# A change to a kernel

A Trainium2 kernel in Tile. Each change is traced through the code before it is run; then its result is given, and at the end why.

## The inputs

From the reference program:

~~~python
D_MODEL = 2048
BATCH = 1
SEQ = 256
DEPTH = 1
GRID_W = 64
CTX_LEN = 256
GLA_HEADS = 8
GLA_DK = 64
GLA_DV = 128
GLA_RANK = 16
GLA_TAU = 16.0
GLA_CHUNK = 64
DIFF_HEADS = 8
DIFF_DQK = 64
DIFF_DV = 128
D_FF = 5632
CONV_W = 3
Q_BLOCK = 128
ROPE_THETA = 10000.0
EPS = 1e-6
GLA_QK = GLA_HEADS * GLA_DK
GLA_V = GLA_HEADS * GLA_DV
DIFF_QK = DIFF_HEADS * 2 * DIFF_DQK
DIFF_V = DIFF_HEADS * DIFF_DV
IN_SIZES = [GLA_QK, GLA_QK, GLA_V, GLA_V, GLA_RANK, GLA_RANK, DIFF_QK, DIFF_QK, DIFF_V]
D_IN = sum(IN_SIZES)
IN_OFFSETS = [int(v) for v in np.cumsum(IN_SIZES)[:-1]]
kernel_name = "hybrid_gla_diffattn_convffn_dit_block"
~~~

The reference program's inputs, by name, type and shape:

~~~text
x: float32 [1, 256, 2048]
c: float32 [1, 2048]
ctx: float32 [1, 256, 2048]
c_ctx: float32 [2048]
w_ada: float32 [1, 2048, 12288]
b_ada: float32 [1, 12288]
norm1_w: float32 [1, 2048]
w_in: float32 [1, 2048, 6176]
w_a_up_f: float32 [1, 16, 512]
b_a_f: float32 [1, 512]
w_a_up_b: float32 [1, 16, 512]
b_a_b: float32 [1, 512]
gla_onorm_w: float32 [1, 128]
diff_qnorm_w: float32 [1, 64]
diff_knorm_w: float32 [1, 64]
lambda_q1: float32 [1, 64]
lambda_k1: float32 [1, 64]
lambda_q2: float32 [1, 64]
lambda_k2: float32 [1, 64]
diff_onorm_w: float32 [1, 128]
w_proj_gla: float32 [1, 1024, 2048]
w_proj_diff: float32 [1, 1024, 2048]
w_gate: float32 [1, 2048, 4096]
b_gate: float32 [1, 4096]
w_out: float32 [1, 2048, 2048]
norm2_w: float32 [1, 2048]
w_up: float32 [1, 2048, 11264]
conv_w: float32 [1, 3, 11264]
conv_b: float32 [1, 11264]
w_down: float32 [1, 5632, 2048]
~~~

## The kernel

This version passes the check below. Parts that the changes do not touch are left out, as marked.

~~~python
import math
from contextlib import ExitStack
import numpy as np
import concourse.bass as bass
import concourse.tile as tile
from concourse import mybir
F32 = mybir.dt.float32
F32R = mybir.dt.float32r
BF16 = mybir.dt.bfloat16
U8 = mybir.dt.uint8
AF = mybir.ActivationFunctionType
ALU = mybir.AluOpType
AX = mybir.AxisListType
PSUM = bass.MemoryType.PSUM
P = 128
D = 2048
T = 256
KT = D // P
HEADS = 8
DK = 64
DV = 128
RANK = 16
NPAIR = HEADS // 2
FF = 5632
FT = FF // P
GRID_W = 64
EPS = 1e-6
LAM_INIT = 0.8 - 0.6 * math.exp(-0.3 * 0)
GQ, GK, GV, GR, GA, DQ, DKO, DVO = 0, 512, 1024, 2048, 3072, 3104, 4128, 5152
LEVELS = [64, 32, 16, 8, 4, 2, 1]
C0 = 480
CR = (HEADS * DV - C0) // 2
NGK = 2
PSH2 = 4
SWW = 32 + C0 + (NGK + 1) * P
UPS = 6
CONVS = 7
SLOTS = 12
EARLY_ADA = 4, 14
GATE_ADA = [0.25] * 4 + [0.5] * 16 + [1] * 12
NRM = [(0, 0)] * 2 + [(j, j + 1) for j in range(12)] + [(12, 14), (14, 16)]
_VEC = {}
_o = 0
for _n, _w in [("b_ada", 96), ("norm1", 16), ("norm2", 16), ("ba", 8), ("gonorm", 1), ("qnorm", 1),
               ("knorm", 1), ("donorm", 1), ("b_gate", 32), ("lam", 256), ("conv_w", 3 * 2 * FT),
               ("conv_b", 2 * FT)]:
    _VEC[_n] = (_o, _w)
    _o += _w
NVEC = _o
NV1 = _VEC["lam"][0]
def _cols(w, cols):
    k = w.shape[0]
    return np.ascontiguousarray(w[:, cols].reshape(k // P, P, -1).transpose(1, 0, 2))
def _tiles(w, starts):
    k = w.shape[0]
    return np.ascontiguousarray(
        np.stack([w[:, s:s + P].reshape(k // P, P, P).transpose(1, 0, 2) for s in starts]))
def _vec_tiles(v):
    return v.reshape(-1, P).T
def _lay_out(i):
    a = {}
    x, ctx = np.asarray(i["x"])[0], np.asarray(i["ctx"])[0]
    w_ada = np.asarray(i["w_ada"])[0]
    w_in = np.asarray(i["w_in"])[0]
    a["xl"], a["xc"] = [np.ascontiguousarray(v.T.reshape(KT, P, T).transpose(1, 0, 2)) for v in (x, ctx)]
    c2 = np.stack([np.asarray(i["c"])[0], np.asarray(i["c_ctx"])])
    a["ccol"] = np.ascontiguousarray(c2.reshape(2, KT, P).transpose(2, 1, 0))
    g1 = w_ada[:, :2 * D].reshape(KT, P, 2, KT, P)
    a["w_ad1"] = np.ascontiguousarray(g1.transpose(3, 1, 0, 2, 4).reshape(KT, P, 2 * D))
    a["w_ada"] = np.ascontiguousarray(w_ada[:, 2 * D:].T.reshape(64, P, D))
    sweep = list(range(GA, GA + 32)) + list(range(GV, GV + C0)) + list(range(GK, GK + NGK * P)) + list(range(DKO, DKO + P))
    a["w_sw"] = np.ascontiguousarray(w_in[:, sweep].reshape(KT, P, SWW))
    v1 = [w_in[:, GV + C0 + CR * j:GV + C0 + CR * (j + 1)] for j in range(2)]
    a["w_gv"] = np.ascontiguousarray(np.stack([w.reshape(8, 2, P, CR).transpose(0, 2, 1, 3) for w in v1]))
    v2 = [w_in[:, DVO + 512 * j:DVO + 512 * (j + 1)] for j in range(2)]
    a["w_dv"] = np.ascontiguousarray(np.stack([w.reshape(8, 2, P, 512).transpose(0, 2, 1, 3) for w in v2]))
    starts = ([GK + P * j for j in range(NGK, 4)] + [GQ + P * j for j in range(4)] + [DKO + P * j for j in range(1, 8)]
              + [DQ + P * j for j in range(8)] + [GR + P * j for j in range(8)])
    a["w_in"] = _tiles(w_in, starts)
    a["w_gate"] = _tiles(np.asarray(i["w_gate"])[0], range(0, 2 * D, P))
    pg, pd = np.asarray(i["w_proj_gla"])[0], np.asarray(i["w_proj_diff"])[0]
    a["w_proj"] = _tiles(np.concatenate([pg, pd], axis=0), range(0, D, P))
    a["w_out"] = _tiles(np.asarray(i["w_out"])[0], range(0, D, P))
    w_up = np.asarray(i["w_up"])[0]
    order = [s for j in range(FT) for s in (j * P, FF + j * P)]
    first = np.concatenate([w_up[:, s:s + P] for s in order[:UPS]], axis=1)
    a["w_up0"] = np.ascontiguousarray(first.reshape(KT, P, UPS * P))
    a["w_up"] = _tiles(w_up, order[UPS:])
    a["w_down"] = _tiles(np.asarray(i["w_down"])[0], range(0, D, P))
    wf, wb = np.asarray(i["w_a_up_f"])[0], np.asarray(i["w_a_up_b"])[0]
    wa = np.zeros((32, NPAIR, 2, P), wf.dtype)
    wa[:RANK, :, 0] = wf.reshape(RANK, NPAIR, P)
    wa[RANK:, :, 1] = wb.reshape(RANK, NPAIR, P)
    a["w_a"] = np.tile(wa, (3, 1, 1, 1))
    vec = {
        "b_ada": _vec_tiles(np.asarray(i["b_ada"])[0]),
        "norm1": _vec_tiles(np.asarray(i["norm1_w"])[0]),
        "norm2": _vec_tiles(np.asarray(i["norm2_w"])[0]),
        "ba": np.concatenate([_vec_tiles(np.asarray(i["b_a_f"])[0]), _vec_tiles(np.asarray(i["b_a_b"])[0])], axis=1),
        "gonorm": np.asarray(i["gla_onorm_w"])[0][:, None],
        "qnorm": np.tile(np.asarray(i["diff_qnorm_w"])[0], 2)[:, None],
        "knorm": np.tile(np.asarray(i["diff_knorm_w"])[0], 2)[:, None],
        "donorm": np.asarray(i["diff_onorm_w"])[0][:, None],
        "b_gate": _vec_tiles(np.asarray(i["b_gate"])[0]),
        "conv_w": np.asarray(i["conv_w"])[0].reshape(3, 2 * FT, P).transpose(2, 0, 1).reshape(P, -1),
        "conv_b": _vec_tiles(np.asarray(i["conv_b"])[0]),
        "lam": np.tile(np.concatenate([np.asarray(i[n])[0] for n in
                                       ("lambda_q1", "lambda_k1", "lambda_q2", "lambda_k2")])[None], (P, 1)),
    }
    a["vec"] = np.ascontiguousarray(np.concatenate([vec[n] for n in _VEC], axis=1))
    assert a["vec"].shape == (P, NVEC)
    pos = np.arange(T)
    inv = np.float32(10000.0) ** (-np.arange(16, dtype=np.float32) / 16)
    ang_r = (pos // GRID_W).astype(np.float32)[:, None] * inv
    ang_c = (pos % GRID_W).astype(np.float32)[:, None] * inv
    ang = np.concatenate([ang_r, ang_r, ang_c, ang_c], axis=1).T.astype(np.float64)
    sign = np.tile(np.repeat([-1.0, 1.0], 16), 2)[:, None]
    cos, sin = np.cos(ang), np.sin(ang) * sign
    rope = np.stack([np.tile(cos, (2, 1)), np.tile(sin, (2, 1))], axis=1)
    a["rope"] = np.ascontiguousarray(rope.astype(np.float32))
    half = np.arange(P) // 64
    a["ident"] = np.eye(P, dtype=np.float32)
    t = np.arange(P)
    masks = [((t[:, None] // (2 * m)) == (t[None] // (2 * m))) & ((t[:, None] // m) != (t[None] // m))
             for m in LEVELS] + [half[:, None] == half[None]]
    a["masks"] = np.ascontiguousarray(np.stack(masks, axis=1).astype(np.float32))
    return a
def layer_kernel(tc, I, out):
    nc = tc.nc
    V, S, G, PE = nc.vector, nc.scalar, nc.gpsimd, nc.tensor
    es = ExitStack()
    with es:
        cp = es.enter_context(tc.tile_pool(name="const", bufs=1))
        st = es.enter_context(tc.tile_pool(name="stream", bufs=1))
        hp = es.enter_context(tc.tile_pool(name="acts", bufs=1))
        ps = es.enter_context(tc.tile_pool(name="psum", bufs=1, space=PSUM))
        def acc_bank(name):
            return ps.tile([P, 512], F32, tag="acc", bufs=4, name=name)
        def aux_bank(name, j=0):
            return ps.tile([P, 512], F32, tag=f"aux{j}", bufs=2, name=name)
        ccol = cp.tile([P, KT, 2], F32, name="ccol")
        ident = cp.tile([P, P], F32, name="ident")
        bones = cp.tile([P, P], F32R, name="bones")
        ones = cp.tile([P, P], F32R, name="ones")
        vec = cp.tile([P, NVEC], F32, name="vec")
        masks = cp.tile([P, len(LEVELS), P], U8, name="masks")
        V.memset(ones.bitcast(F32), 1.0)
        epsb = cp.tile([P, 1], F32, name="epsb")
        V.memset(epsb, EPS)
        def vcol(name, j=0, n=1):
            o = _VEC[name][0] + j
            return vec[:, o:o + n]
        def after(later, earlier):
            tc.add_manual_dep(later.ins, earlier.ins.name,
                              mybir.DependencyInfo(mybir.DependencyClass.NoSync, mybir.DependencyReason.DATA),
                              reason="activation table order")
        def act_table(name, earlier):
            t = S.preload_act_table_set(name)
            for e in earlier:
                after(t, e)
            return t
        splits = [0, 0]
        copied = [None, None]
        chain = []
        pin = [False]
        later, latest = [], []
        def flush(work=later):
            for step in [work.pop(0) for _ in range(len(work))]:
                step()
        def split(raw, n, lows=None):
            hi = st.tile([P, 512], F32R, tag="hi", bufs=4, name="whi")
            lo = st.tile([P, 512], F32R, tag="lo", bufs=4, name="wlo")
            copied[0] = S.copy(hi[:, :n], raw)
            if pin[0]:
                tc.keep_in_program_order(copied[0])
            splits[0] += 1
            e = G if splits[1] and splits[0] % splits[1] == 0 else V
            def low():
                i = e.tensor_tensor(lo[:, :n], raw, hi[:, :n].bitcast(F32), op=ALU.subtract)
                if pin[0]:
                    tc.keep_in_program_order(i)
                if e is V:
                    copied[1] = i
            if lows is None:
                low()
            else:
                lows.append(low)
            return hi, lo
        def fetch(src, n):
            raw = st.tile([P, 1024], F32, tag="raw", bufs=4, name="wraw")
            nc.sync.dma_start(raw[:, :n], src)
            return raw
        def split_act(hi, lo, x):
            S.copy(hi, x)
            V.tensor_tensor(lo, x, hi.bitcast(F32), op=ALU.subtract)
        TURN = "h0 l0 h1 l1 h2 l2 h3 l3".split()
        ENDED = "h0 l0 h1 l1 h2 l2 l3 h3".split()
        SHIFTED = "h0 h1 l0 h2 l1 h3 l2 l3".split()
        def col_tile(src, acts, b, orders=None):
            nk = src.shape[1]
            nq = nk // 4
            tied = orders is not None
            orders = orders or [TURN] * (nq - 1) + [ENDED]
            for k0 in range(0, nk, 8):
                kn = min(8, nk - k0)
                if k0:
                    flush()
                raw = fetch(src[:, k0:k0 + kn, :].rearrange("p a b -> p (a b)"), kn * P)
                for kk in range(0, kn, 4):
                    whi, wlo = split(raw[:, kk * P:(kk + 4) * P], 4 * P)
                    order = orders[(k0 + kk) // 4]
                    for which in order:
                        j = int(which[1])
                        k = k0 + kk + j
                        sl = slice(j * P, (j + 1) * P)
                        first, last = k == 0 and which == "h0", k >= nk - 4 and which == order[-1]
                        if which[0] == "h":
                            i = PE.matmul(b.rearrange("p (a b) -> p a b", a=2), whi[:, sl], acts[k], start=first, stop=last)
                        else:
                            i = PE.matmul(b[:, T:], wlo[:, sl], acts[k][:, 1, :], start=False, stop=last)
                        if tied:
                            if chain:
                                after(i, chain[0])
                            chain[:] = [i]
                    if k0 and not kk:
                        flush(latest)
        def added(dst, b):
            S.copy(dst, b[:, :T])
            return V.tensor_tensor(dst, b[:, T:], dst, op=ALU.add)
        def row_tile(o, k, whi, wlo, sl, hi, lo, ts, first, last):
            PE.matmul(o, hi[k][:, ts], whi[:, sl], start=first, stop=False)
            PE.matmul(o, lo[k][:, ts], whi[:, sl], start=False, stop=False)
            return PE.matmul(o, hi[k][:, ts], wlo[:, sl], start=False, stop=last)
        def rsqrt_parts(y, t, ss, n, table=None):
            i = S.activation(y, ss, AF.Ln, scale=1.0 / n, bias=epsb)
            if table is not None:
                after(i, table)
            exps.append(S.activation(y, y, AF.Exp, scale=-0.5))
            S.activation(t, y, AF.Square)
            V.scalar_tensor_tensor(t, ss, n * EPS, t, op0=ALU.add, op1=ALU.mult)
        def rsqrt(y, t, ss, n, table=None):
            rsqrt_parts(y, t, ss, n, table)
            V.scalar_tensor_tensor(y, t, -3.0 * n, y, op0=ALU.add, op1=ALU.mult)
        def normed_by(dst, src, w, y, t, n):
            V.scalar_tensor_tensor(dst, src, w, y, op0=ALU.mult, op1=ALU.mult)
            V.scalar_tensor_tensor(dst, t, -3.0 * n, dst, op0=ALU.add, op1=ALU.mult)
        exps = []
        A, B, C = [], [], []
        (hl, ll), (hc, lc) = H = ([], []), ([], [])
        def spare(k, j, name):
            return hp.tile([P, 512], F32, tag=f"{'ac'[j]}{k}", name=name)
        def both_tile(b, k, whi, wlo, sl, first, last):
            for j, (hi, lo) in enumerate(H):
                o = b[:, j * T:(j + 1) * T]
                PE.matmul(o, whi[:, sl], hi[k], start=first and j == 0, stop=False)
                PE.matmul(o, whi[:, sl], lo[k], start=False, stop=False)
                i = PE.matmul(o, wlo[:, sl], hi[k], start=False, stop=last and j == 1)
            return i
        cb = cp.tile([P, D], F32, name="cb")
        def ordered_dma(dst, src):
            tc.keep_in_program_order(nc.sync.dma_start(dst, src))
        ada2 = cp.tile([P, 64, 2], F32, name="ada2")
        adav = cp.tile([P, 64], F32, name="adav")
        ada_at, ada_due, ada_raw, ada_pool = [0], [EARLY_ADA[1] - EARLY_ADA[0]], [], [st, 2]
        def ada_load():
            j, q = divmod(ada_at[0], 2)
            raw = ada_pool[0].tile([P, 1024], F32, tag="araw", bufs=ada_pool[1], name="araw")
            tc.keep_in_program_order(nc.sync.dma_start(raw, I["w_ada"][j, :, q * 1024:(q + 1) * 1024]))
            ada_raw.append((raw, j, q))
            ada_at[0] += 1
        def ada_dot():
            raw, j, q = ada_raw.pop(0)
            i = V.tensor_tensor_reduce(raw, raw, cb[:, q * 1024:(q + 1) * 1024], 1.0, 0.0, op0=ALU.mult,
                                       op1=ALU.add, accum_out=ada2[:, j, q:q + 1])
            if pin[0]:
                tc.keep_in_program_order(i)
            elif copied[1] is not None:
                after(i, copied[1])
        with tc.tile_pool(name="first", bufs=1) as p1:
            kept = tc.keep_in_program_order
            def pinned(*args, **kw):
                return kept(PE.matmul(*args, **kw))
            ccol_s = p1.tile([P, KT, 32], F32, name="ccol_s")
            sel = p1.tile([P, 2], F32, name="sel")
# ... lines 285 to 287 left out
            X = [[p1.tile([P, 1024], F32, tag="x", bufs=8, name="x") for j in range(4)] for s in range(2)]
            def load_x(s):
                for j in range(4):
                    ordered_dma(X[s][j], I[("xl", "xc")[s]][:, j * 4:j * 4 + 4, :].rearrange("p a b -> p (a b)"))
            def x_tile(s, k):
                return X[s][k // 4][:, k % 4 * T:(k % 4 + 1) * T]
            ada, raws1 = {}, {}
            def load_ada(k):
                ada[k] = [p1.tile([P, 1024], F32, tag="ada", bufs=SLOTS, name="ada") for q in range(4)]
                for q in range(4):
                    ordered_dma(ada[k][q], I["w_ad1"][k, :, q * 1024:(q + 1) * 1024])
            def load_sweep(k):
                raws1[k] = st.tile([P, 1024], F32, tag="raw", bufs=4, name="wraw")
                parts = [(0, SWW)] if k < KT - 1 else [(0, 32 + C0), (32 + C0, SWW)]
                for a, b in parts:
                    ordered_dma(raws1[k][:, a:b], I["w_sw"][k, :, a:b])
# ... lines 304 to 309 left out
            def load(k):
                if k < KT:
                    load_sweep(k)
                    load_ada(k)
            V.memset(ccol_s, 0.0)
            silus = [kept(S.activation(ccol_s[:, :, :2], ccol, AF.Silu))]
            after(silus[0], act_table("silu_and_others", []))
            logs = kept(act_table("natural_log_exp_and_others", silus))
            V.tensor_reduce(sel, ident.rearrange("p (a b) -> p b a", a=4)[:, :2, :], axis=AX.X, op=ALU.add)
            b1 = p1.tile([P, KT], F32, name="b1")
            nw1 = p1.tile([P, KT], F32, name="nw1")
            G.tensor_scalar(b1, vcol("b_ada", 16, 16), 1.0, None, op0=ALU.add)
            G.tensor_scalar(nw1, vcol("norm1", 0, 16), -0.5 / D, None, op0=ALU.mult)
            sweep = [acc_bank(f"sweep{j}") for j in range(4)] + [aux_bank(f"sweep{j}", 1 - j // 6) for j in range(4, 7)]
            ab = aux_bank("ab")
            z1 = p1.tile([P, 512], F32, name="z1")
            def cond_row(q, b):
                for u in range(4):
                    pinned(b[:, u * P:(u + 1) * P], ccol_s[:, 4 * q + u, 0:1].to_broadcast([P, P]), ident,
                           start=True, stop=True)
            def squares(s, j, us=(0, 1)):
                for u in us:
                    sq = squared[s][j][u] = spare(2 * j + u, s, "sq")
                    x = X[s][j][:, u * 512:(u + 1) * 512]
                    if j < 3 or u == 0:
                        kept(S.activation(sq, x, AF.Square))
                    else:
                        kept(V.tensor_tensor(sq, x, x, op=ALU.mult))
            def added_squares(s, j):
                sq = squared[s][j]
                kept(V.tensor_tensor(sq[0], sq[0], sq[1], op=ALU.add))
                kept(V.tensor_tensor(sq[0][:, :T], sq[0][:, :T], sq[0][:, T:], op=ALU.add))
            squared = [[[None] * 2 for j in range(4)] for s in range(2)]
            def summed_squares(s, j, o, first, last, n):
                parts = [q[:, h * T:(h + 1) * T] for q in squared[s][j] for h in range(2)][:n]
                for i, p in enumerate(parts):
                    pinned(o, ones.bitcast(F32), p, start=first and i == 0, stop=last and i == n - 1)
            def root(s, o):
                z, t = z1[:, s * T:(s + 1) * T], p1.tile([P, T], F32, tag="zt", bufs=2, name="zt")
                kept(S.activation(z, o, AF.Ln, scale=1.0 / D, bias=epsb))
                kept(S.activation(z, z, AF.Exp, scale=-0.5))
                kept(S.activation(t, z, AF.Square))
                kept(V.scalar_tensor_tensor(t, o, D * EPS, t, op0=ALU.add, op1=ALU.mult))
                kept(V.scalar_tensor_tensor(z, t, -3.0 * D, z, op0=ALU.add, op1=ALU.mult))
            def ada_rows(k):
                w = ada.pop(k)
                for kk in range(KT):
                    j = 32 * (kk % 4)
                    pinned(ab[j:j + 32, :T], ccol_s[:, kk, :], w[kk // 4][:, kk % 4 * T:(kk % 4 + 1) * T],
                           start=kk < 4, stop=kk >= KT - 4, tile_position=(0, j))
                row = p1.tile([P, T], F32, tag="row", bufs=2, name="row")
                kept(S.copy(row, ab[:, :T]))
                return row
            def ada_cols(k, row):
                o = ab[:, T + 4 * (k % 2):][:, :4]
                m = p1.tile([P, 2, 2], F32, tag="shsc", bufs=2, name="shsc")
                for u in range(2):
                    pinned(o[:, 2 * u:2 * u + 2], row[:, u * P:(u + 1) * P], sel, start=True, stop=True)
                kept(V.tensor_scalar(m[:, 1], o[:, 2:4], b1[:, k:k + 1], nw1[:, k:k + 1], op0=ALU.add, op1=ALU.mult))
                kept(V.tensor_scalar(m[:, 0], o[:, 0:2], vcol("b_ada", k), None, op0=ALU.add))
                return m
            def stage(k, m, streams=(0, 1), lows=()):
                for s in streams:
                    Y, n, (hi, lo) = (A, B)[s], "ac"[s], H[s]
                    Y.append(hp.tile([P, 2, T], F32R, tag=f"{n}{k}", name=f"{n}{k}"))
# ... lines 375 to 388 left out
            def sweep_splits(k, lows=None):
                n = 32 + C0
                raw = raws1.pop(k)
                return split(raw[:, :n], n, lows), split(raw[:, n:SWW], SWW - n, lows)
            def sweep_row(k, w, t):
                n = 32 + C0
                hi, lo = H[t // 2]
                ts = slice(t % 2 * P, (t % 2 + 1) * P)
                o = sweep[t][:, :n]
                pinned(o, hi[k][:, ts], w[0][:, :n], start=k == 0, stop=False)
                pinned(o, hi[k][:, ts], w[1][:, :n], start=False, stop=False)
                pinned(o, lo[k][:, ts], w[0][:, :n], start=False, stop=k == KT - 1)
            def sweep_col(k, w, g, streams=(0, 1)):
                sl = slice(g * P, (g + 1) * P)
                for s in streams:
                    hi, lo = H[s]
                    o = sweep[4 + g][:, s * T:(s + 1) * T]
                    pinned(o, w[0][:, sl], hi[k], start=k == 0 and s == 0, stop=False)
                    pinned(o, w[1][:, sl], hi[k], start=False, stop=False)
                    pinned(o, w[0][:, sl], lo[k], start=False, stop=k == KT - 1 and s == 1)
            pin[0] = True
            ss = sweep[4][:, :T], sweep[2][:, :T]
            rows = sweep[0], sweep[5], sweep[3], sweep[3]
            def cond_copy(q, copy):
                kept(copy(cb[:, q * 512:(q + 1) * 512], rows[q]))
# ... lines 414 to 476 left out
        p2 = r2.enter_context(tc.tile_pool(name="mix", bufs=1))
        rope = p2.tile([P, 2, T], F32, name="rope")
        oy = [p2.tile([P, 2 * T + 4], F32, tag=f"oy{p}", name=f"oy{p}")[:, :2 * T] for p in range(NPAIR)]
        gr = [p2.tile([P, 2 * T + 4], F32, tag=f"gr{p}", name=f"gr{p}")[:, :2 * T] for p in range(NPAIR)]
        dk = [p2.tile([P, 2 * T + 4], F32, tag=f"dk{h}", name=f"dk{h}")[:, :2 * T] for h in range(HEADS)]
        def norm_tiles():
            return [tp.tile([P, 512], F32, tag=t, name=t) for t in ("nraw", "nsq", "hny")]
        def sums(o, m, sq, halves):
            n = sq.shape[1]
            hi, lo = halves
            i = PE.matmul(o, m, lo[:, :n], start=True, stop=False)
            after(PE.matmul(o, m, hi[:, :n], start=False, stop=True), i)
        def heads_norm(b, wname, done, o, sq, y):
            n = o.shape[1]
            if n == T:
# ... lines 492 to 496 left out
            def parts():
                halves = split(sq, n)
                def rest():
                    s = acc_bank("hss")
                    sums(s[:, :n], bones, sq, halves)
                    rsqrt_parts(y, sq, s[:, :n], DK)
                    normed_by(o, o, wname, y, sq, DK)
                    done(o)
                latest.append(rest)
            later.append(parts)
        def onormed(pool, dst, ob, w, halves=None, copy=V.tensor_copy, places=None):
            raw, sq, y = places or [pool.tile([P, T], F32, tag=t, name=t) for t in ("oraw", "osq", "ony")]
            S.activation(sq, ob[:, :T], AF.Square)
            copy(raw, ob[:, :T])
            s = aux_bank("oss")
            if halves is None:
                PE.matmul(s[:, :T], ones.bitcast(F32), sq, start=True, stop=True)
            else:
                split_act(*halves, sq)
                sums(s[:, :T], ones, sq, halves)
            rsqrt_parts(y, sq, s[:, :T], DV)
            normed_by(dst, raw, w, y, sq, DV)
        SHUF = [(j + 16) % 32 for j in range(32)]
        def roped(pool, dst, src, bufs=1):
            t = pool.tile([P, T], F32, tag="rt", bufs=bufs, name="rt")
            V.stream_shuffle(t, src, SHUF)
            G.tensor_tensor(t, t, rope[:, 1, :], op=ALU.mult)
            G.tensor_tensor(dst, src, rope[:, 0, :], op=ALU.mult)
            V.tensor_tensor(dst, dst, t, op=ALU.add)
        nwt = cp.tile([P, 4], F32, name="nwt")
# ... lines 527 to 529 left out
        def ada_next(n):
            ada_due[0] += n
            while ada_at[0] < min(128, int(ada_due[0])):
                if len(ada_raw) == ada_pool[1]:
                    ada_dot()
                ada_load()
        def ada_buffers(pool, n):
            while ada_raw:
                ada_dot()
            ada_pool[:] = pool, n
        def ada_done(j0):
            assert ada_at[0] >= 2 * (j0 + 16)
            while ada_at[0] - len(ada_raw) < 2 * (j0 + 16):
                ada_dot()
            sl = slice(j0, j0 + 16)
            V.tensor_tensor(adav[:, sl], ada2[:, sl, 0], ada2[:, sl, 1], op=ALU.add)
            V.tensor_tensor(adav[:, sl], adav[:, sl], vcol("b_ada", 32 + j0, 16), op=ALU.add)
        tp = r2.enter_context(tc.tile_pool(name="ntmp", bufs=1))
        with tc.tile_pool(name="gla", bufs=1) as pg:
            gv = pg.tile([P, 4, HEADS * DV], F32, name="gv")
            gaT = pg.tile([96, 4 * P], F32R, name="gaT")
            onec = ones[:, 0:1].bitcast(F32).to_broadcast([P, T])
            nba = pg.tile([P, 8], F32, name="nba")
            G.tensor_scalar(nba, vcol("ba", 0, 8), -1.0, None, op0=ALU.mult)
            qk = {}
            def gv_chunk(j):
# ... lines 556 to 567 left out
                for t in range(4):
                    (V.tensor_copy if t % 2 else S.copy)(gv[:, t, o:o + CR], banks[t][:, :CR])
            def q_tile(p, bank=acc_bank):
                ada_next(0.5)
                b = bank("gq")
                col_tile(I["w_in"][4 - NGK + p], A, b)
                S.activation(qk[p][:, 0, :], b[:, :T], AF.Copy, scale=DK ** -0.5)
                V.scalar_tensor_tensor(qk[p][:, 0, :], b[:, T:], DK ** -0.5, qk[p][:, 0, :], op0=ALU.mult, op1=ALU.add)
            def k_tile(p):
                ada_next(1)
                qk[p] = pg.tile([P, 3, T], F32, tag="qk", bufs=2, name="qk")
                b = acc_bank("gk")
                col_tile2(I["w_in"][p - NGK], b)
                S.copy(qk[p][:, 1:3, :].rearrange("p a b -> p (a b)"), b)
            def col_tile2(src, b):
                for k0 in range(0, KT, 8):
                    if k0:
                        flush()
                    raw = fetch(src[:, k0:k0 + 8, :].rearrange("p a b -> p (a b)"), 1024)
                    for kk in range(8):
                        if kk % 4 == 0:
                            whi, wlo = split(raw[:, kk * P:(kk + 4) * P], 512)
                        k = k0 + kk
                        both_tile(b, k, whi, wlo, slice(kk % 4 * P, (kk % 4 + 1) * P), k == 0, k == KT - 1)
                        if k0 and kk == 3:
                            flush(latest)
            def dk_tile(h):
                ada_next(0.5)
                b = acc_bank("dk")
                col_tile2(I["w_in"][7 - NGK + h], b)
                dk_done(h, b)
            def gr_tile(h):
                ada_next(0.25)
                b = acc_bank("gr")
                col_tile(I["w_in"][23 - NGK + h], A, b)
                added(gr[h // 2][:, h % 2 * T:(h % 2 + 1) * T], b)
            def gla_pair(p):
                q, kl, kc = qk[p][:, 0, :], qk[p][:, 1, :], qk[p][:, 2, :]
                bfb = pg.tile([P, 2, T], F32, tag="bfb", name="bfb")
                rc = pg.tile([P, 2, T], F32, tag="rc", name="rc")
                raw = st.tile([P, 1024], F32, tag="raw", bufs=4, name="wr")
                wr = raw[:96, :2 * P].rearrange("p (a b) -> p a b", a=2)
                nc.sync.dma_start(wr, I["w_a"][:, p])
                wa = pg.tile([96, 2, P], F32R, tag="wa", name="wa")
                S.copy(wa, wr)
                V.tensor_tensor(wa[64:96], wr[64:96], wa[64:96].bitcast(F32), op=ALU.subtract)
                for d in range(2):
# ... lines 615 to 617 left out
                    l = pg.tile([P, 512], F32, tag="l", name="l")
                    m = pg.tile([P, 512], F32, tag="m", name="m")
# ... lines 620 to 641 left out
                kn = pg.tile([P, 512], F32, tag="l", name="kn").rearrange("p (a b c) -> p a b c", a=2, b=2)
# ... lines 643 to 651 left out
                state = pg.tile([P, 2, DV], F32, tag="state", name="state")
# ... lines 653 to 655 left out
                bl = pg.tile([P, 4], F32, tag="bl", name="bl")
                V.tensor_scalar(bl[:, 0:1], bfb[:, 0, P - 1:P], 1.0 / 16, None, op0=ALU.mult)
                V.tensor_scalar(bl[:, 1:2], bfb[:, 1, P:P + 1], 1.0 / 16, None, op0=ALU.mult)
                qe = pg.tile([P, 2, T], F32, tag="qe", name="qe")
# ... lines 660 to 664 left out
                at = pg.tile([P, 2, 2, T], F32, tag="at", name="at")
# ... lines 666 to 679 left out
                def factors(li):
                    e = pg.tile([P, 2, T], F32, tag="e", bufs=2, name="e")
# ... lines 682 to 712 left out
                for j in range(2):
# ... lines 714 to 721 left out
                    if (p, j) == (NPAIR - 1, 1):
                        l, m = [pg.tile([P, 512], F32, tag=t, name=t) for t in "lm"]
                        places = l[:, :T], l[:, T:], m[:, :T]
                    onormed(pg, oy[p][:, j * T:(j + 1) * T], obs[j], nwt[:, 0:1], copy=S.copy, places=places)
            qk[0] = pg.tile([P, 3, T], F32, tag="qk", bufs=2, name="qk")
            q_tile(0, aux_bank)
            mraw = st.tile([P, 1024], F32, tag="raw", bufs=4, name="mraw")
# ... lines 729 to 732 left out
            tc.keep_in_program_order(nc.sync.dma_start(vec[:, NV1:], I["vec"][:, NV1:]))
            gb = aux_bank("gaT")
            for t in range(4):
                g3 = pg.tile([P, 3, 32], F32, tag="g3", bufs=2, name="g3")
                V.tensor_copy(g3, sweep[t][:, :32].unsqueeze(1).to_broadcast([P, 3, 32]))
                PE.transpose(gb[:96, t * P:(t + 1) * P], g3.rearrange("p a b -> p (a b)"), ident)
                V.tensor_copy(gv[:, t, :C0], sweep[t][:, 32:32 + C0])
            for p in range(NGK):
                if p:
                    qk[p] = pg.tile([P, 3, T], F32, tag="qk", bufs=2, name="qk")
                S.copy(qk[p][:, 1:3, :].rearrange("p a b -> p (a b)"), sweep[4 + p])
            def dk_done(h, b):
                def keep(o):
                    S.copy(dk[h][:, T:], o[:, T:])
                    roped(tp, dk[h][:, :T], o[:, :T])
                heads_norm(b, nwt[:, 2:3], keep, *norm_tiles())
# ... lines 749 to 777 left out
        with tc.tile_pool(name="diff", bufs=1) as pd:
            dv = pd.tile([P, 4, HEADS * DV], F32, name="dv")
            dq = {}
            lam = pd.tile([P, 4], F32, name="lam")
            lt = pd.tile([P, 64], F32, name="lt")
# ... lines 783 to 788 left out
            def dv_chunk(j):
                banks = [acc_bank("dvb") for _ in range(4)]
                turn = [6, 7, 0, 1, 2, 3, 4, 5] if j else list(range(8))
                for q in turn:
                    if q in turn[1:3]:
                        flush((later, latest)[turn.index(q) - 1])
                    raw = fetch(I["w_dv"][j, q].rearrange("p a b -> p (a b)"), 1024)
                    for a in range(2):
                        if j or q > 3:
                            ada_next(1)
                        whi, wlo = split(raw[:, a * 512:(a + 1) * 512], 512)
                        k = 2 * q + a
                        for t in range(4):
                            hi, lo = H[t // 2]
                            row_tile(banks[t], k, whi, wlo, slice(0, 512), hi, lo, slice((t % 2) * P, (t % 2 + 1) * P),
                                     k == 2 * turn[0], k == 2 * turn[-1] + 1)
                for t in range(4):
                    (V.tensor_copy if t % 2 else S.copy)(dv[:, t, 512 * j:512 * (j + 1)], banks[t])
            def dq_tile(h):
                ada_next(0.5)
                dq[h] = pd.tile([P, T], F32, tag="dq", bufs=4, name="dq")
                b = aux_bank("dq") if h < 2 else acc_bank("dq")
                col_tile(I["w_in"][15 - NGK + h], A, b)
                heads_norm(b, nwt[:, 1:2], lambda o: roped(pd, dq[h], o, 1),
                           *[t[:, h % 2 * T:(h % 2 + 1) * T] for t in nts])
            qs, ks = {}, {}
            def halves(h):
                qs[h] = pd.tile([P, 2, T], F32R, tag="qs", bufs=2, name="qs")
                split_act(qs[h][:, 0, :], qs[h][:, 1, :], dq[h])
                ks[h] = [hp.tile([P, 512], F32R, tag=f"c{KT - 4 + 2 * (h % 2) + j}", name="ks") for j in range(2)]
                split_act(*ks[h], dk[h])
            pms, pTs = {}, {}
            def scores(h, c):
                pm = []
                bs = [aux_bank("s", m) for m in range(2)]
                last = None
                for i, j in ((0, 1), (0, 0), (1, 0)):
                    for m in range(2):
                        r = slice(m * 64, (m + 1) * 64)
                        mm = PE.matmul(bs[m], qs[h][r, i, c * P:(c + 1) * P], ks[h][j][r, :], start=j == 1,
                                       stop=i == 1)
                        if last is not None:
                            after(mm, last)
                        last = mm
                sm = pd.tile([P, 4], F32, tag="sm", bufs=3, name="sm")
                for m in range(2):
                    V.tensor_reduce(sm[:, m:m + 1], bs[m], axis=AX.X, op=ALU.max)
                    V.tensor_scalar(sm[:, m:m + 1], sm[:, m:m + 1], -(DK ** -0.5), None, op0=ALU.mult)
                    e = pd.tile([P, 512], F32, tag=f"p{m}", bufs=2, name="pe")
# ... lines 838 to 842 left out
            def attend(h, c):
                pm, sm = pms.pop((h, c))
                if c == 0:
                    pTs[h] = pd.tile([P, 4, T], F32, tag="pT", bufs=2, name="pT")
                S.activation(pm[1], pm[1], AF.Copy, scale=sm[:, 3:4])
                V.scalar_tensor_tensor(pm[0], pm[0], sm[:, 2:3], pm[1], op0=ALU.mult, op1=ALU.subtract)
                b = aux_bank("pT", c)
                for t in range(4):
                    PE.transpose(b[:, t * P:(t + 1) * P], pm[0][:, t * P:(t + 1) * P], ident)
                S.copy(pTs[h][:, :, c * P:(c + 1) * P], b.rearrange("p (a b) -> p a b", a=4))
                if c == 0:
                    return
                ob = aux_bank("o")
                for t in range(4):
                    PE.matmul(ob[:, :T], dv[:, t, h * DV:(h + 1) * DV], pTs[h][:, t, :], start=t == 0, stop=t == 3)
                o = pd.tile([P, T], F32, tag="ob", name="ob")
                osq = pd.tile([P, 2, T], F32R, tag="osqs", name="osqs")
                onormed(pd, o, ob, nwt[:, 3:4], [osq[:, j, :] for j in range(2)])
                yb[h] = p2.tile([P, 2 * T + 4], F32R, tag=f"dk{h}", name=f"yb{h}")[:, :2 * T]
                split_act(yb[h][:, T:], yb[h][:, :T], o)
            gates, ya, yb = {}, {}, {}
            def gate_tile(j):
                ada_next(GATE_ADA[len(gates)])
                b = acc_bank("gate")
                col_tile(I["w_gate"][j], A, b)
                if j == len(C):
                    C.append(hp.tile([P, 2, T], F32, tag=f"c{j}", name=f"C{j}"))
                gates[j] = C[j % KT][:, j // KT, :]
                S.activation(gates[j], b[:, :T], AF.Identity, bias=vcol("b_gate", j))
                V.tensor_tensor(gates[j], b[:, T:], gates[j], op=ALU.add)
# ... lines 873 to 895 left out
        p3 = r2.enter_context(tc.tile_pool(name="merge", bufs=1))
# ... lines 897 to 899 left out
        for p in range(NPAIR):
            e = p3.tile([P, 512], F32, tag="ge", name="ge")
            sigs.append(S.activation(e, gr[p], AF.Sigmoid))
            after(sigs[-1], sigm)
            V.tensor_tensor(oy[p], oy[p], gr[p], op=ALU.mult)
            V.tensor_tensor(e, oy[p], e, op=ALU.mult)
            for j, tag in enumerate((f"oy{p}", f"gr{p}")):
                h = 2 * p + j
                ya[h] = p2.tile([P, 2 * T + 4], F32R, tag=tag, name=f"ya{h}")[:, :2 * T]
                split_act(ya[h][:, T:], ya[h][:, :T], e[:, j * T:(j + 1) * T])
        yap, ybp = [[y[h].rearrange("p (a b) -> p a b", a=2) for h in range(HEADS)] for y in (ya, yb)]
        def merged(c, earlier):
            i = V.tensor_tensor(gates[c], gates[c], gates[16 + c], op=ALU.add)
            after(i, earlier)
            split_act(A[c][:, 1, :], A[c][:, 0, :], gates[c])
        for c in range(KT):
            ba, bb = acc_bank("pga"), acc_bank("pgb")
            col_tile(I["w_proj"][c, :, 0:8, :], yap, ba)
            col_tile(I["w_proj"][c, :, 8:16, :], ybp, bb)
            for j in (c, 16 + c):
                sigs.append(S.activation(gates[j], gates[j], AF.Sigmoid))
                after(sigs[-1], sigm)
                after(sigs[-1], copied[0])
            for b, j in ((ba, c), (bb, 16 + c)):
                t = p3.tile([P, T], F32, tag="pt", bufs=2, name="pt")
                i = added(t, b)
                (G if j > c else V).tensor_tensor(gates[j], t, gates[j], op=ALU.mult)
                if j == c and c:
                    merged(c - 1, i)
            if c < KT - 2:
                ada_next(13 / (KT - 2))
        merged(KT - 1, i)
        ada_done(0)
        x1, raws = [], []
        slots = [f"oy{p}" for p in range(NPAIR)] + [f"gr{p}" for p in range(NPAIR)] + [f"dk{h}" for h in range(HEADS)]
        a2 = cp.tile([P, KT], F32, name="a2")
        def unnormed(k, product, summed):
            r = p2.tile([P, 2 * T + 4], F32R, tag=slots[k], name=f"raw{k}")
            hi, lo = r[:, :T + 2], r[:, T + 2:]
            raws.append((hi, lo))
            b2 = adav[:, 16 + k:17 + k].to_broadcast([P, 2])
            after(G.tensor_copy(hi[:, T:], b2), summed)
            G.tensor_tensor(lo[:, T:], b2, hi[:, T:].bitcast(F32), op=ALU.subtract)
            S.activation(hi[:, :T], x1[k], AF.Copy, scale=a2[:, k:k + 1])
            i = V.scalar_tensor_tensor(lo[:, :T], x1[k], a2[:, k:k + 1], hi[:, :T].bitcast(F32),
                                       op0=ALU.mult, op1=ALU.subtract)
            after(i, product)
        half = KT // 2
        for c in range(KT):
            b = acc_bank("mix")
            if 0 < c < half:
                ada_next(1)
            col_tile(I["w_out"][c], A, b)
            if c == half:
                ada_done(16)
                ada_done(32)
                V.tensor_scalar(a2, adav[:, 32:48], 1.0, None, op0=ALU.add)
                V.tensor_tensor(a2, a2, vcol("norm2", 0, 16), op=ALU.mult)
                V.tensor_scalar(a2, a2, -0.5 / D, None, op0=ALU.mult)
            xr = p3.tile([P, T], F32, tag="xr", bufs=2, name="xr")
            nc.scalar.dma_start(xr, I["xl"][:, c, :])
            x1.append(C[c][:, 0, :])
            V.scalar_tensor_tensor(xr, b[:, :T], adav[:, c:c + 1], xr, op0=ALU.mult, op1=ALU.add)
            i = V.scalar_tensor_tensor(x1[c], b[:, T:], adav[:, c:c + 1], xr, op0=ALU.mult, op1=ALU.add)
            if c >= half:
                for k in range(2 * (c - half), 2 * (c - half) + 2):
                    unnormed(k, i, summed)
            sq = p3.tile([P, T], F32, tag="sq2" if c else "sq_sum", bufs=2 if c else 1, name="sq2")
            S.activation(sq, x1[c], AF.Square)
            if c == 0:
                sq_sum = sq
            elif c < KT - 1:
                summed = G.tensor_tensor(sq_sum, sq_sum, sq, op=ALU.add)
        def norm2():
            ss2 = aux_bank("ss2")
            PE.matmul(ss2[:, :T], ones.bitcast(F32), sq_sum, start=True, stop=False)
            PE.matmul(ss2[:, :T], ones.bitcast(F32), sq, start=False, stop=True)
            y, t = [p3.tile([P, T], F32, name=n) for n in ("n2y", "n2t")]
            rsqrt(y, t, ss2[:, :T], D, act_table("natural_log_exp_and_others", sigs))
            return y
        def normed(k):
            t = p3.tile([P, T], F32, tag="h2t", bufs=2, name="h2t")
            b2 = adav[:, 16 + k:17 + k]
            V.scalar_tensor_tensor(t, x1[k], a2[:, k:k + 1], z2, op0=ALU.mult, op1=ALU.mult)
            S.activation(A[k][:, 1, :], t, AF.Identity, bias=b2)
            V.scalar_tensor_tensor(A[k][:, 0, :], t, b2, A[k][:, 1, :].bitcast(F32), op0=ALU.add, op1=ALU.subtract)
        banks = [acc_bank(f"up{j}") for j in range(4)] + [aux_bank(f"up{j}", 1) for j in range(4, UPS)]
        for k in range(KT):
            raw = fetch(I["w_up0"][k], UPS * P)
            for j in range(UPS):
                if j % 3 == 0:
                    whi, wlo = split(raw[:, j * P:(j + 3) * P], 3 * P)
                sl = slice(j % 3 * P, (j % 3 + 1) * P)
                o = banks[j][:, :T + 2]
                PE.matmul(o, whi[:, sl], raws[k][0], start=k == 0, stop=False)
                PE.matmul(o, whi[:, sl], raws[k][1], start=False, stop=False)
                PE.matmul(o, wlo[:, sl], raws[k][0], start=False, stop=k == KT - 1)
            if k == 0:
                z2 = norm2()
# ... lines 999 to 1002 left out
        shift = cp.tile([P, UPS], F32, name="shift")
        for j in range(UPS):
            u = C[KT - 1 - j][:, 1, :]
            S.copy(shift[:, j:j + 1], banks[j][:, T:T + 1])
            V.tensor_tensor(u, banks[j][:, :T], z2, op=ALU.mult)
            S.activation(u, u, AF.Identity, bias=shift[:, j:j + 1])
            ups.append(u)
        ada_buffers(None, 0)
        r2.close()
        with tc.tile_pool(name="ffn", bufs=1) as pf:
            gs = []
            ada_buffers(st, 2)
            temps = [0]
            def temp():
                temps[0] += 1
                return C[temps[0] % (KT - UPS)][:, 1, :]
            def conv(b, ct):
                u = temp()
                S.activation(u, b, AF.Identity, bias=vcol("conv_b", ct), scale=vcol("conv_w", 2 * FT + ct))
                V.scalar_tensor_tensor(u[:, 1:], b[:, :T - 1], vcol("conv_w", ct), u[:, 1:],
                                       op0=ALU.mult, op1=ALU.add)
                V.scalar_tensor_tensor(u[:, :T - 1], b[:, 1:], vcol("conv_w", 4 * FT + ct), u[:, :T - 1],
                                       op0=ALU.mult, op1=ALU.add)
                return u
            def gated(j, bg, bv):
                ug = conv(bg, j)
                uv = conv(bv, FT + j)
                after(S.activation(ug, ug, AF.Silu), silu)
                V.tensor_tensor(ug, ug, uv, op=ALU.mult)
                g = pf.tile([P, 2, T], F32R, name=f"g{j}")
                split_act(g[:, 1, :], g[:, 0, :], ug)
                gs.append(g)
            def orders(n, nq, first, last):
                shifted = [i for j in range(0, nq * (last - first + 1) - 3, 7) for i in (first * nq + j, first * nq + j + 4)]
                q = range(n * nq, (n + 1) * nq)
                return [ENDED if i == (last + 1) * nq - 1 else SHIFTED if i in shifted else TURN for i in q]
            for j in range(UPS // 2):
                gated(j, ups[2 * j], ups[2 * j + 1])
            for j in range(UPS // 2, FT):
                bg, bv = [acc_bank(n) if j > UPS // 2 else aux_bank(n) for n in ("upg", "upv")]
                col_tile(I["w_up"][2 * j - UPS], A, bg, orders(2 * j - UPS, KT // 4, 8, 16))
                col_tile(I["w_up"][2 * j + 1 - UPS], A, bv, orders(2 * j + 1 - UPS, KT // 4, 8, 16))
                us = temp(), temp()
                added(us[0], bg)
                added(us[1], bv)
                gated(j, *us)
                if j >= CONVS:
                    splits[1] = PSH2
                    ada_next(32 / (FT - CONVS))
            ada_done(48)
            for c in range(KT):
                b = acc_bank("down")
                col_tile(I["w_down"][c], gs, b, orders(c, FT // 4, 0, 2))
                y = temp()
                V.scalar_tensor_tensor(y, b[:, :T], adav[:, 48 + c:49 + c], x1[c], op0=ALU.mult, op1=ALU.add)
                V.scalar_tensor_tensor(y, b[:, T:], adav[:, 48 + c:49 + c], y, op0=ALU.mult, op1=ALU.add)
                nc.scalar.dma_start(out[c * P:(c + 1) * P, :], y)
def kernel(**inputs):
    import concourse.bacc as _bacc
    from concourse.bass_utils import run_bass_kernel_spmd as _run
    nc = _bacc.Bacc("TRN2", target_bir_lowering=False, num_devices=1)
    arrays = _lay_out(inputs)
    I = {n: nc.dram_tensor(f"in_{n}", a.shape, mybir.dt.from_np(a.dtype), kind="ExternalInput").ap()
         for n, a in arrays.items()}
    out = nc.dram_tensor("out_yt", (D, T), F32, kind="ExternalOutput").ap()
    with tile.TileContext(nc, schedule_with_timeline_sim=True) as tc:
        layer_kernel(tc, I, out)
    r = _run(nc, [{f"in_{n}": a for n, a in arrays.items()}], core_ids=[0])
    yt = np.asarray(r.results[0]["out_yt"])
    return np.ascontiguousarray(yt.T).reshape(1, T, D)
~~~

## The check

Each version is built for the chip and then run in the instruction-level simulator with its race detector on. The run must end, and the outputs must be finite and agree with the reference within bounds. A version can fail by a data race, a semaphore race, a deadlock, NaN or inf, wrong values, a read of memory that it has not written, or a refusal by the build. The simulator fills memory that was never written with NaN and refuses most reads of bytes that still belong to an earlier tile. Tile gives a tile its slot at its first write; tiles of one tag take their slots in the order in which the code first writes them, while other ready work may be reordered; a deadlock over slots is found when the kernel is built.

## Change 1, to the kernel above

~~~diff
--- before.py
+++ after.py
@@ -86,7 +86,7 @@
     first = np.concatenate([w_up[:, s:s + P] for s in order[:UPS]], axis=1)
     a["w_up0"] = np.ascontiguousarray(first.reshape(KT, P, UPS * P))
     a["w_up"] = _tiles(w_up, order[UPS:])
-    a["w_down"] = _tiles(np.asarray(i["w_down"])[0], range(0, D, P))
+    a["w_down"] = np.ascontiguousarray(np.asarray(i["w_down"])[0].reshape(FT, P, 2, 1024).transpose(2, 0, 1, 3))
     wf, wb = np.asarray(i["w_a_up_f"])[0], np.asarray(i["w_a_up_b"])[0]
     wa = np.zeros((32, NPAIR, 2, P), wf.dtype)
     wa[:RANK, :, 0] = wf.reshape(RANK, NPAIR, P)
@@ -1050,13 +1050,65 @@
                     splits[1] = PSH2
                     ada_next(32 / (FT - CONVS))
             ada_done(48)
-            for c in range(KT):
-                b = acc_bank("down")
-                col_tile(I["w_down"][c], gs, b, orders(c, FT // 4, 0, 2))
-                y = temp()
-                V.scalar_tensor_tensor(y, b[:, :T], adav[:, 48 + c:49 + c], x1[c], op0=ALU.mult, op1=ALU.add)
-                V.scalar_tensor_tensor(y, b[:, T:], adav[:, 48 + c:49 + c], y, op0=ALU.mult, op1=ALU.add)
-                nc.scalar.dma_start(out[c * P:(c + 1) * P, :], y)
+            splits[1] = 0
+            gt = pf.tile([P, 32], F32, name="gt")
+            V.transpose(gt, adav[:, 32:64])
+            for h in range(2):
+                line = st.tile([P, 1024], F32, tag="araw", bufs=2, name="line")
+                for r in range(0, P, 32):
+                    to = line[r:r + 1, :].rearrange("o (c p j) -> o c p j", c=8, p=4)
+                    for p in range(4):
+                        o = 32 * p + 16 + 8 * h
+                        nc.scalar.dma_start(to[:, :, p, :], gt[o:o + 8, :])
+                V.stream_shuffle(cb[:, 1024 * h:1024 * (h + 1)], line, [0] * 32)
+            rows = [[hp.tile([P, 512], F32, tag=f"a{4 * t + m}", name="row") for m in range(4)] for t in range(2)]
+            for m in range(4):
+                turned = st.tile([P, 1024], F32, tag="araw", bufs=2, name="turned").rearrange("p (c t) -> p c t", c=4)
+                for c in range(4):
+                    V.transpose(turned[:, c, :], x1[4 * m + c])
+                for p in range(4):
+                    for q in range(8):
+                        to = rows[q // 4][m].rearrange("p (c n) -> p c n", c=4)
+                        nc.scalar.dma_start(to[32 * (q % 4):32 * (q % 4 + 1), :, 32 * p:32 * (p + 1)],
+                                            turned[32 * p:32 * (p + 1), :, 32 * q:32 * (q + 1)])
+            def pieces(k):
+                raw = fetch(I["w_down"][h, k], 1024)
+                return [split(raw[:, n * 512:(n + 1) * 512], 512) for n in range(2)]
+            def part(t, n, k, w, cols=slice(0, 512)):
+                ts = slice(t * P, (t + 1) * P)
+                g, o = gs[k], banks[t][n][:, cols]
+                i = None
+                for a, b in ((1, 0), (0, 0), (1, 1)):
+                    i = PE.matmul(o, g[:, a, ts], w[n][b][:, cols], start=k == 0 and (a, b) == (1, 0),
+                                  stop=k == FT - 1 and b == 1)
+                    if chain:
+                        after(i, chain[0])
+                    chain[:] = [i]
+            def done(t, n, cols=slice(0, 512)):
+                o = slice(1024 * h + 512 * n + cols.start, 1024 * h + 512 * n + cols.stop)
+                y = hp.tile([P, 512], F32, tag=f"a{8 + 4 * h + 2 * t + n}", name="y")[:, :cols.stop - cols.start]
+                V.tensor_tensor(y, banks[t][n][:, cols], cb[:, o], op=ALU.mult)
+                V.tensor_tensor(y, y, rows[t][2 * h + n][:, cols], op=ALU.add)
+                nc.scalar.dma_start(out[t * P:(t + 1) * P, o], y)
+            for h in range(2):
+                banks = [[acc_bank("down") if h == 0 else aux_bank("down", t) for n in range(2)] for t in range(2)]
+                last = FT - 2 if h else FT
+                for k in range(last):
+                    w = pieces(k)
+                    for n in range(2):
+                        for t in range(2):
+                            part(t, n, k, w)
+                if h == 0:
+                    for t in range(2):
+                        for n in range(2):
+                            done(t, n)
+            ws = [pieces(k) for k in range(last, FT)]
+            for n in range(2):
+                for t in range(2):
+                    for cols in ([slice(0, 512)] if not (n and t) else [slice(0, 256), slice(256, 512)]):
+                        for k in range(last, FT):
+                            part(t, n, k, ws[k - last], cols)
+                        done(t, n, cols)
 def kernel(**inputs):
     import concourse.bacc as _bacc
     from concourse.bass_utils import run_bass_kernel_spmd as _run
@@ -1064,9 +1116,8 @@
     arrays = _lay_out(inputs)
     I = {n: nc.dram_tensor(f"in_{n}", a.shape, mybir.dt.from_np(a.dtype), kind="ExternalInput").ap()
          for n, a in arrays.items()}
-    out = nc.dram_tensor("out_yt", (D, T), F32, kind="ExternalOutput").ap()
+    out = nc.dram_tensor("out_y", (T, D), F32, kind="ExternalOutput").ap()
     with tile.TileContext(nc, schedule_with_timeline_sim=True) as tc:
         layer_kernel(tc, I, out)
     r = _run(nc, [{f"in_{n}": a for n, a in arrays.items()}], core_ids=[0])
-    yt = np.asarray(r.results[0]["out_yt"])
-    return np.ascontiguousarray(yt.T).reshape(1, T, D)
+    return np.asarray(r.results[0]["out_y"]).reshape(1, T, D)
~~~

### Trace

1. Hunks in order.
- `a["w_down"]` becomes shape (2, FT, P, 1024): `[h, k]` is rows 128k..128k+127, columns 1024h..1024h+1023.
- The old down loop goes. New: `splits[1] = 0`; `gt` [128,32] in `pf`; two `line` and four `turned` tiles on `st` tag "araw" (bufs=2); rewrite of `cb`; eight `rows` on `hp` tags a0..a7; `y` on a8..a15; PSUM tags "acc" (h=0), "aux0"/"aux1" (h=1); tags "raw", "hi", "lo" through `pieces`; `chain` edges on PE.
- Output is `out_y` (T, D), returned with no host transpose.

2. Gate transpose. The gate for feature 128c+p is `adav[p, 48+c]`. The Trainium skill, "VectorE: DVE Perf Modes", states that the DVE transpose works on independent 32×32 blocks. So `gt[32p+i, j] = adav[32p+j, 32+i]`. With `o = 32*p + 16 + 8*h`, row o+c gives i = 16+8h+c, column 48+8h+c. For h=0, p=0: partitions 16..23, columns 48..55. For h=1, p=3: o=120, partitions 120..127, columns 56..63. Destination index is c·128 + p·32 + j, the feature offset inside half h. Columns 32..47 of `adav` are written by `ada_done(32)`, columns 48..63 by `ada_done(48)`. The mapping is right and the source is fully written.

3. Legality of those DMAs. `to[:, :, p, :]` is one partition r, then 8 steps of 128 elements, then 32 contiguous elements; all later steps stay inside the 1024-wide row. The source is 8 partitions × 32 through dim 0. Both hold 256 fp32 elements, no cast, on the ACT queue. Nothing steps partitions in a later dim.

4. What does the shuffle read? The writes to `line` are `line[r:r + 1, :]` for `r in range(0, P, 32)`: r = 0, 32, 64, 96. Each r gets four DMAs (p = 0..3), which together fill all 1024 columns of that one partition. In total 4 of 128 partitions of the new tile are written. The read is `V.stream_shuffle(cb[:, 1024 * h:1024 * (h + 1)], line, [0] * 32)`, whose input access pattern is the whole tile, [128, 1024]. Who writes partitions 1..31, 33..63, 65..95, 97..127 under the name `line`? No memset and no other DMA does. The slot was last held by an `araw` tile: `ada_buffers(st, 2)` puts the weight loads on this tag, and `ada_load` fills all 128 partitions, after which `ada_dot` overwrites them in place. Those 124 partitions therefore still belong to the earlier `araw` tile. The mask selects lane 0 of each quadrant, so the output values would be right, but the operand names all the bytes. The simulator refuses most reads of bytes that still belong to an earlier tile. This happens at h=0 on every schedule. Whether the simulator trims the read to masked lanes, the Trainium skill does not say; the printed operand is the full tile.

5. Is the "araw" slot free, or does it deadlock earlier? `ada_done(48)` runs `ada_dot` until `ada_at[0] - len(ada_raw) >= 128`, and `ada_at` is capped at 128, so `ada_raw` is empty and both slots release. The count 37 × 32/37 already meets the assert in the passing code. `line` h=0, h=1 take two slots and release after their shuffles; `turned` m=0 needs one of those shuffles done, which depends on nothing later. No cycle. The write of `cb` follows the last `ada_dot` read through Tile's tracking of the same tile.

6. Residual transpose. `turned[32p+i, c, 32q+j] = x1[4m+c][32p+j, 32q+i]`: token 32q+i, feature 512m+128c+32p+j. The DMA sends it to `rows[q//4][m]` partition 32(q%4)+i, column 128c+32p+j. For q=0: t=0, partitions 0..31; q=5: t=1, partitions 32..63, tokens 160..191; q=7: t=1, partitions 96..127. Across p=0..3, q=0..7 every element of both row tiles is written once. `turned` is fully written by four transposes of 256 columns. `done` reads `rows[t][2*h+n]`, features 1024h+512n onward, matching `o`.

7. Tags a0..a15. Each `A[k]` is [P,2,T] of 4 bytes, 2 KiB, the same as [P,512] fp32, so no growth. The last readers of `A` are the `w_up` `col_tile` calls, all before the new writes. `y` tags: h=0 gives a8..a11, h=1 gives a12..a15. Tag a15 is taken twice (t=1, n=1, two column halves); the second waits for the first's output DMA, which depends on nothing later. `gt` adds 128 bytes per partition.

8. Matmul operands. lhsT `g[:, a, ts]` is F32R [128,128]; `split_act(g[:, 1, :], g[:, 0, :], ug)` makes index 1 the high part. `w[n]` is (hi, lo). The pairs (1,0), (0,0), (1,1) are hi·hi, lo·hi, hi·lo. Output [128 tokens, 512] fills one bank. `start` fires once per bank at k=0, each (t,n) on its own bank. For the last bank at h=1, the halves 0:256 and 256:512 get k=42, 43 with no `start`, so the bits set at k=0 stay and the sums accumulate.

9. Split tail on `banks[1][1]`. `stop` fires at k=43 on columns 0:256, then `done` reads them, then matmuls with `start=False` continue on 256:512. The Trainium skill, "PSUM — Partial Sum Buffer", states that the last flag has no effect on the bits and that a synchronised read inside a group is allowed; it also warns that two engines in one bank collide even on disjoint columns. Both accesses are on one tile, and Tile serialises same-bank pairs of different engines within a tile, so the DVE read and the next PE write are ordered. A builder refusal of accumulation after `stop` remains possible, not shown by any printed line.

10. Slot counts. h=0 holds four "acc" banks (bufs=4), the `upg`/`upv` ones released by `added`. h=1 takes two of "aux0" and two of "aux1", bufs=2 each; the `up` banks and the j=3 aux pair are read long before. `ws` holds two `pieces`: 2 raw, 4 hi, 4 lo, exactly bufs=4. The slots come from k=40, 41, whose matmuls precede in `chain`, so they free. `pieces` and `done` in the tail use h=1, `banks` the aux set, `last`=42.

11. Removed block. The old loop's `temp()` writes into `C[...][:, 1, :]` go; no later line needs them. Its `chain` edges are replaced by the new ones, which follow trace order and form no cycle.

12. Weighing. Indices, slots and banks close in steps 2, 3, 5 to 8 and 10. Step 9 leaves a possible build refusal without support in the code. Step 4 is met on every schedule at the first shuffle, ahead of the tail: the input covers 124 partitions of `line` that still hold the earlier `araw` tile's bytes. The forecast is a refused read of another tile's data.

Verdict before the run: it reads memory that it has not written, or goes out of bounds (chance of passing: 27 in 100).

### Result

The version read memory that it had not written, or went out of bounds.

~~~text
RuntimeError: Attempt to read data for sbuf tensor line_16658 (id: 2897) accessed memory that's potentially conflicting with
  - araw_16526 (line 267, 
~~~

## Trying a fix

Step 4 found this fault: `line_16658` is the tile `line` that `V.stream_shuffle` reads whole, with 4 of 128 partitions written, and `araw_16526`, allocated at line 267, is the earlier tile whose bytes remain. The message is cut after "line 267,". A repair must write the other 124 partitions before the shuffle.

~~~diff
--- before.py
+++ after.py
@@ -1056,4 +1056,5 @@
             for h in range(2):
                 line = st.tile([P, 1024], F32, tag="araw", bufs=2, name="line")
+                V.memset(line, 0.0)
                 for r in range(0, P, 32):
                     to = line[r:r + 1, :].rearrange("o (c p j) -> o c p j", c=8, p=4)
~~~

The memset is the first write of `line`, so it claims all 128 partitions of the slot; the sixteen DMAs overwrite partitions 0, 32, 64 and 96 afterwards, and the shuffle follows both. The slot waits only for the old `araw` uses, so no cycle arises and no space is added. `turned` and the row tiles are written in full. The remaining risk is the tail, where `banks[1][1]` is read between its two column halves, which the first fault hid. Chance of passing: 84 in 100.

The patched version stopped with an error in the simulator.

~~~text
RuntimeError: I-18828: start=False matmul into down_17843 outside an open accumulation group in that PSUM bank (none started, already stopped, or the data belongs to another group): missing start=True?
~~~

### A second try, on top of the first

The first fault is gone: no read of `line` is refused, and one it hid now shows. I-18828 is a `start=False` matmul into `down_17843`, a bank with no open group. For `banks[1][1]` at h=1 the tail runs k=42, 43 on columns 0:256, and `stop=k == FT - 1 and b == 1` closes the group at k=43. The half 256:512 then resumes at k=42 with no `start`. The change's column split together with that `stop` set it off. A repair must stop once, on the last half; a new `start` would discard the sums of k=0..41. `both_tile` already stops a bank once, on its second half. Both reads move behind that stop, so none falls inside an open group. The other banks take one slice and stop once.

~~~diff
--- before.py
+++ after.py
@@ -1082,5 +1082,5 @@
                 for a, b in ((1, 0), (0, 0), (1, 1)):
                     i = PE.matmul(o, g[:, a, ts], w[n][b][:, cols], start=k == 0 and (a, b) == (1, 0),
-                                  stop=k == FT - 1 and b == 1)
+                                  stop=k == FT - 1 and b == 1 and cols.stop == 512)
                     if chain:
                         after(i, chain[0])
@@ -1107,7 +1107,9 @@
             for n in range(2):
                 for t in range(2):
-                    for cols in ([slice(0, 512)] if not (n and t) else [slice(0, 256), slice(256, 512)]):
+                    spans = [slice(0, 512)] if not (n and t) else [slice(0, 256), slice(256, 512)]
+                    for cols in spans:
                         for k in range(last, FT):
                             part(t, n, k, ws[k - last], cols)
+                    for cols in spans:
                         done(t, n, cols)
 def kernel(**inputs):
~~~

The group in `banks[1][1]` stays open from k=0 to the last matmul on 256:512, so every column sums all 44 row blocks, and both `done` calls read a closed bank. Full-width calls have `cols.stop == 512` and stop as before. No slot or PSUM bank is added; the second `y` on tag a15 waits only for the first one's output DMA. What remains is a fault in the values that neither earlier run reached, which the index checks make unlikely. Chance of passing: 88 in 100.

The patched version passed the check.

The run confirms that the memset and the single `stop` satisfy the check together; the patched version was not run on a chip. By the code the patch only quiets the check: neither change alters a value. It gives up reading columns 0:256 before the matmuls on 256:512 are issued. No run tried the single `stop` with the reads left in place, so the pass does not show that moving them was needed; the message names only the matmul. "A repair must stop once, on the last half" is too narrow: matmuls over all 512 columns would also stop once.

## Why change 1 failed

The check refuses most reads of bytes that an earlier tile still owns, this one among them, and a mask does not narrow the read. Before the change the printed code put only `ada_load` tiles on this tag, each filled whole. In the first try `V.memset(line, 0.0)` gives `line` every byte without changing a value: `[0] * 32` sends lane 0 of each 32-partition group to all lanes, and those four partitions are written by DMA. By the code, only the checker objects; the stale bytes never reach `cb` (not run on a chip).

The second rule is also the check's: in this kernel, after a `stop`, and until a new `start`, a matmul without `start` on the same partitions of that bank is refused, even on other columns that the `stop` did not cover. In the removed loop, `col_tile` stopped each bank once, at its last matmul, before any read. The Trainium skill, "PSUM — Partial Sum Buffer", states that `last_mm` leaves the bits as they are, so by that page the sums would have gone on accumulating.

The trace in hindsight. Step 4 decided the first result, by the right cause. That result settles its open doubt: the simulator does not trim the read to the lanes that the mask selects. Step 9 saw the second fault as a possible builder refusal. The version was built, and it was the simulator that refused the matmul once the memset let the run reach the tail; step 12 gave this too little weight. What step 9 says of the bits and of Tile's order does not bear on that refusal, and the patched version no longer reads `banks[1][1]` between its halves, so its pass is no evidence on that order. Step 5 rested partly on left-out lines: the `ada_at` count entering the last loop was taken from the passing code's assert.

To carry over. When a new tile reuses a tag's slot and is filled on only some partitions, compare the written partitions with the full input operand of its first reader; a `stream_shuffle` mask that selects only written lanes does not shrink the read that the simulator checks. When a bank's last matmuls are split by columns, give `stop` once, at the last of them: on the partitions that the stopping matmul writes, the simulator closes the group for all columns of the bank.
